# A change to a kernel

A Trainium2 kernel in Tile for eight cores. Each change is traced through the code before it is run; then its result is given, and at the end why.

## The inputs

From the reference program:

~~~python
D_MODEL = 2048
BATCH = 1
SEQ = 512
DEPTH = 1
CHUNK = 64
PLE_DIM = 256
DN_HEADS = 16
DN_HEAD_DIM = 128
DN_WIDTH = DN_HEADS * DN_HEAD_DIM
SHORT_CONV = 4
CONV_CH = D_MODEL
CONV_KERNEL = 31
N_BRANCHES = 2
EPS = 1e-6
IN_SIZES = (3 * DN_WIDTH,
            DN_WIDTH,
            DN_HEADS,
            DN_HEADS,
            2 * CONV_CH,
            CONV_CH,
            N_BRANCHES * D_MODEL)
IN_COLS = sum(IN_SIZES)
kernel_name = "hybrid_gdn_conformer_streaming_block"
_drawn_inputs = setup_float32
def setup_float32(seed: int = 0) -> dict:
    key = jax.random.key(0)
    ks = jax.random.split(key, 24)
    f32 = jnp.float32
    nrm = lambda k, shape, s: jax.random.normal(k, shape, f32) * s
    gain = lambda k, shape: 1.0 + 0.05 * jax.random.normal(k, shape, f32)
    dt = jnp.exp(jax.random.uniform(ks[7], (DEPTH, DN_HEADS), f32, np.log(1e-3), np.log(1e-1)))
    return {
        "x": nrm(ks[0], (BATCH, SEQ, D_MODEL), 1.0),
        "p": nrm(ks[1], (DEPTH, BATCH, SEQ, PLE_DIM), 1.0),
        "g_pre": gain(ks[2], (DEPTH, D_MODEL)),
        "w_in": nrm(ks[3], (DEPTH, D_MODEL, IN_COLS), D_MODEL ** -0.5),
        "b_gate": nrm(ks[4], (DEPTH, N_BRANCHES * D_MODEL), 0.02),
        "w_conv_qkv": nrm(ks[5], (DEPTH, SHORT_CONV, 3 * DN_WIDTH), SHORT_CONV ** -0.5),
        "a_log": jnp.log(jax.random.uniform(ks[6], (DEPTH, DN_HEADS), f32, 1.0, 16.0)),
        "dt_bias": dt + jnp.log(-jnp.expm1(-dt)),
        "g_dn_out": gain(ks[8], (DEPTH, DN_HEAD_DIM)),
        "w_dw": nrm(ks[9], (DEPTH, CONV_KERNEL, CONV_CH), CONV_KERNEL ** -0.5),
        "b_dw": nrm(ks[10], (DEPTH, CONV_CH), 0.02),
        "ln_g": gain(ks[11], (DEPTH, CONV_CH)),
        "ln_b": nrm(ks[12], (DEPTH, CONV_CH), 0.02),
        "w_br_a": nrm(ks[13], (DEPTH, DN_WIDTH, D_MODEL), DN_WIDTH ** -0.5),
        "w_br_b": nrm(ks[14], (DEPTH, CONV_CH, D_MODEL), CONV_CH ** -0.5),
        "w_out": nrm(ks[15], (DEPTH, D_MODEL, D_MODEL), D_MODEL ** -0.5),
        "g_post": gain(ks[16], (DEPTH, D_MODEL)),
        "w_ple_gate": nrm(ks[17], (DEPTH, D_MODEL, D_MODEL), D_MODEL ** -0.5),
        "w_ple_proj": nrm(ks[18], (DEPTH, PLE_DIM, D_MODEL), PLE_DIM ** -0.5),
        "g_ple": gain(ks[19], (DEPTH, D_MODEL)),
    }
def setup_float32(seed=0):
    import zlib
    import numpy as np
    out = dict(_drawn_inputs(seed))
    spreads = {}
    factors = {'b_gate': 8.0, 'b_dw': 4.292, 'ln_g': 3.024, 'ln_b': 8.0}
    for name, (base, spread) in spreads.items():
        noise = np.random.default_rng([zlib.crc32(name.encode()), seed]).standard_normal(out[name].shape)
        drawn = base * np.exp(spread * noise) if base else spread * noise
        out[name] = __import__('jax').numpy.asarray(drawn.astype(out[name].dtype))
    for name, factor in factors.items():
        out[name] = (out[name] * factor).astype(out[name].dtype)
    return out
def setup_inputs():
    return {k: jnp.asarray(v).astype(jnp.bfloat16) for k, v in setup_float32(0).items()}
~~~

## The kernel

This version passes the check below.

~~~python
import numpy as np
import ml_dtypes
from concourse import mybir, bass
import concourse.tile as tile
BF = mybir.dt.bfloat16
F32 = mybir.dt.float32
I32 = mybir.dt.int32
ACTF = mybir.ActivationFunctionType
ALU = mybir.AluOpType
G8 = [list(range(8))]
D = 2048
S = 512
KT = 16
EPS = 1e-6
ALL = ("core_a", "core_b", "hbm")
SEG = dict(q=0, k=2048, v=4096, za=6144, b=8192, a=8208, g1=8224, g2=10272, zb=12320, ga=14368, gb=16416)
def input_shard_spec():
    return {
        "a_log": (None, ALL),
        "dt_bias": (None, ALL),
        "w_dw": (None, None, ALL),
        "b_dw": (None, ALL),
        "ln_g": (None, ALL),
        "ln_b": (None, ALL),
        "w_br_a": (None, None, ALL),
        "w_br_b": (None, None, ALL),
        "w_out": (None, None, ALL),
        "g_post": (None, ALL),
        "w_ple_gate": (None, None, ALL),
        "w_ple_proj": (None, None, ALL),
        "g_ple": (None, ALL),
    }
def _consts():
    i = np.arange(128)
    eye = np.eye(128)
    U = (i[:, None] <= i[None, :]).astype(np.float64)
    Mneg = np.where(i[None, :] < i[:, None], -30000.0, 0.0)
    cols = [eye, U, Mneg]
    for l in range(7):
        B = 1 << l
        first = np.array([c for c in range(128) if (c // B) % 2 == 0])
        m = np.zeros((128, 64))
        for n, c in enumerate(first):
            blk = c // (2 * B)
            rows = np.arange(blk * 2 * B + B, blk * 2 * B + 2 * B)
            m[rows, n] = -1.0
        cols.append(m)
    m = np.zeros((128, 64))
    for n, c in enumerate(range(1, 128, 2)):
        m[c - 1, n] = -1.0
    cols.append(m)
    return np.concatenate(cols, axis=1).astype(ml_dtypes.bfloat16)
def kernel(tc, ins, outs):
    nc = tc.nc
    out = outs[0]
    V, A, PE, PL, SP = nc.vector, nc.scalar, nc.tensor, nc.gpsimd, nc.sync
    ctab = nc.inline_tensor(_consts(), name="ctab")
    NCON = 128 * 3 + 64 * 8
    from contextlib import ExitStack
    es = ExitStack()
    with es:
        P = es.enter_context(tc.sbuf_pool(name="main", bufs=1))
        WP = es.enter_context(tc.sbuf_pool(name="wp", bufs=6))
        dl_cm = tc.sbuf_pool(name="dl", bufs=1)
        DL = dl_cm.__enter__()
        TP = es.enter_context(tc.sbuf_pool(name="tmp", bufs=2, side="right"))
        early_cm = tc.sbuf_pool(name="early", bufs=1, side="right")
        E = early_cm.__enter__()
        PA = es.enter_context(tc.psum_pool(name="pacc", bufs=2))
        PD = es.enter_context(tc.psum_pool(name="pd", bufs=6))
        def acc(name="acc"):
            return PA.tile([128, 512], F32, name=name, tag="acc")
        def pd(shape, dt=F32, name="pd"):
            return PD.tile(shape, dt, name=name, tag="pd")
        pid = nc.sync.partition_id()
        w_in = ins["w_in"]
        vr16 = P.tile([16, 128], BF, name="vr16")
        vr = P.tile([64, 256], BF, name="vr")
        V.memset(vr[:], 0.0)
        con = P.tile([128, NCON], BF, name="con")
        al = P.tile([128, 2], BF, name="al")
        dtb = P.tile([128, 2], BF, name="dtb")
        gple = P.tile([128, 256], BF, name="gple")
        gpo = P.tile([128, 256], BF, name="gpo")
        wab = P.tile([128, KT, 4], BF, name="wab")
        xt = [E.tile([128, D], BF, name=f"x{c}", tag=f"x{c}") for c in range(4)]
        def loadx(c):
            SP.dma_start(out=xt[c][:], in_=ins["x"][0, c * 128:(c + 1) * 128, :])
        def loadw(name):
            t = WP.tile([128, KT, 256], BF, name=f"w_{name}", tag="w")
            SP.dma_start(out=t[:], in_=w_in[0, :, bass.ds(pid * 256 + SEG[name], 256)].rearrange("(k p) c -> p k c", p=128))
            return t
        loadx(0)
        SP.dma_start(out=vr16[:], in_=ins["g_pre"].rearrange("o (k p) -> (o k) p", p=128))
        A.dma_start(out=con[:, 0:128], in_=ctab[:, 0:128])
        loadx(1)
        loadx(2)
        loadx(3)
        PL.dma_start(out=al[:], in_=ins["a_log"][0:1, :].to_broadcast([128, 2]))
        PL.dma_start(out=dtb[:], in_=ins["dt_bias"][0:1, :].to_broadcast([128, 2]))
        W = {}
        W["g2"] = WP.tile([128, KT, 256], BF, name="w_g2", tag="w")
        for z in range(2):
            SP.dma_start(out=W["g2"][:, 8 * z:8 * z + 8, :], in_=w_in[0, z * 1024:(z + 1) * 1024, bass.ds(pid * 256 + SEG["g2"], 256)].rearrange("(k p) c -> p k c", p=128))
        for n in range(3):
            SP.dma_start(out=vr[4 * n:4 * n + 4, :], in_=ins["w_conv_qkv"][0, :, bass.ds(pid * 256 + 2048 * n, 256)])
        SP.dma_start(out=vr[12:14, :], in_=ins["b_gate"].rearrange("o (g c) -> (o g) c", g=2)[:, bass.ds(pid * 256, 256)])
        W["g1"] = loadw("g1")
        with nc.allow_non_contiguous_dma(reason="two columns per core"):
            SP.dma_start(out=wab[:, :, 0:2], in_=w_in[0, :, bass.ds(pid * 2 + SEG["b"], 2)].rearrange("(k p) c -> p k c", p=128))
            SP.dma_start(out=wab[:, :, 2:4], in_=w_in[0, :, bass.ds(pid * 2 + SEG["a"], 2)].rearrange("(k p) c -> p k c", p=128))
        PL.dma_start(out=vr[17:18, 0:128], in_=ins["g_dn_out"][:, :])
        PL.dma_start(out=vr[18:49, :], in_=ins["w_dw"][0, :, :])
        PL.dma_start(out=vr[14:15, :], in_=ins["b_dw"][:, :])
        PL.dma_start(out=vr[15:16, :], in_=ins["ln_g"][:, :])
        PL.dma_start(out=vr[16:17, :], in_=ins["ln_b"][:, :])
        PL.dma_start(out=gpo[:], in_=ins["g_post"][0:1, :].to_broadcast([128, 256]))
        PL.dma_start(out=gple[:], in_=ins["g_ple"][0:1, :].to_broadcast([128, 256]))
        PL.dma_start(out=con[:, 128:], in_=ctab[:, 128:])
        for nm in ("q", "k", "v"):
            W[nm] = loadw(nm)
        I_ = con[:, 0:128]
        U_ = con[:, 128:256]
        MN = con[:, 256:384]
        mneg = [con[:, 384 + 64 * l:384 + 64 * (l + 1)] for l in range(7)]
        mU0 = con[:, 384 + 448:384 + 512]
        st_own = P.tile([128, 8], F32, name="st_own")
        ub_own = P.tile([128, 2, S], BF, name="ub_own")
        oa_own = [P.tile([128, 2, 128], BF, name=f"oao{c}") for c in range(4)]
        mx_own = [P.tile([128, 2, 128], BF, name=f"mxo{c}") for c in range(4)]
        x1_own = [P.tile([128, 2, 128], BF, name=f"x1n{c}") for c in range(4)]
        s2_own = [P.tile([128, 1], F32, name=f"s2o{c}") for c in range(4)]
        s3_own = [P.tile([128, 1], F32, name=f"s3o{c}") for c in range(4)]
        fo_own = [P.tile([128, 256], BF, name=f"foo{c}") for c in range(4)]
        cc = {}
        def open_cc(tiles):
            cm = tc.collective(replica_groups=G8, shared_outs=[t[:] for t in tiles], sems=len(tiles))
            x = cm.__enter__()
            cc["cm"], cc["x"] = cm, x
            cc["sem"] = {id(t): x.sems[n] for n, t in enumerate(tiles)}
        def close_cc():
            cc["cm"].__exit__(None, None, None)
        def gather(dst, src):
            d, s = dst[:], src[:]
            if len(s.shape) == 3:
                d = d.rearrange("p r a b -> p r (a b)")
                s = s.rearrange("p a b -> p (a b)")
            ccx, sem = cc["x"], cc["sem"][id(dst)]
            d2 = d
            if len(d.shape) == 2:
                d2 = d.rearrange("p (r f) -> p r f", r=8)
            inc = ccx.remote_dma_broadcast_einops(d2, s, remote_sem=sem, repeat="R p f -> S p R f")
            ccx.wait_inc(sem, inc, acquire=[dst[:]])
        ones = P.tile([128, 1], BF, name="ones")
        V.memset(ones[:], 1.0)
        A.preload_act_table_set("natural_log_exp_and_others")
        gv = P.tile([128, 16], F32, name="gv")
        cv = P.tile([128, 2, 64], F32, name="cv")
        wz = E.tile([128, 512], BF, name="wz")
        V.memset(wz[:], 0.0)
        pw = acc("warm")
        def warm(n):
            for _ in range(n):
                w_ = PE.matmul(pw[:], lhsT=wz[:, 0:128], rhs=wz[:], start=True, stop=True)
            return w_
        warm(8)
        ssx = P.tile([128, 4, 2], F32, name="ssx")
        rx = P.tile([128, 4], F32, name="rx")
        hT = P.tile([128, KT, S], BF, name="hT")
        epsc = P.tile([128, 1], F32, name="epsc")
        V.memset(epsc[:], EPS)
        HX = 1344
        def after(i, j):
            tc.add_manual_dep(i.ins, j.ins.name, mybir.DependencyInfo(mybir.DependencyClass.NoSync, mybir.DependencyReason.DATA), reason="engine order")
        dgs = {}
        so = {"pe": [], "v": [], "a": []}
        xs_ = {}
        def xstat(c):
            junk = E.tile([128, D], BF, name="junk", tag="junk", bufs=1)
            sq_ = A.activation(out=junk[:, 0:HX], in_=xt[c][:, 0:HX], func=ACTF.Square, accum_out=ssx[:, c, 0:1])
            st_ = V.scalar_tensor_tensor(out=junk[:, HX:], in0=xt[c][:, HX:], scalar=1.0, in1=xt[c][:, HX:], op0=ALU.mult, op1=ALU.mult, accum_out=ssx[:, c, 1:2])
            ad_ = V.tensor_tensor(out=ssx[:, c, 0:1], in0=ssx[:, c, 0:1], in1=ssx[:, c, 1:2], op=ALU.add)
            lnv = TP.tile([128, 1], F32, name="lnv")
            ln_ = A.activation(out=lnv[:], in_=ssx[:, c, 0:1], func=ACTF.Ln, scale=1.0 / D, bias=epsc[:])
            ex_ = A.activation(out=rx[:, c:c + 1], in_=lnv[:], func=ACTF.Exp, scale=-0.5)
            dg = TP.tile([128, 128], BF, name="dg")
            dg_ = V.tensor_scalar(out=dg[:], in0=I_, scalar1=rx[:, c:c + 1], scalar2=None, op0=ALU.mult)
            dgs[c] = dg
            xs_[c] = dict(sq=sq_, st=st_, ad=ad_, ln=ln_, ex=ex_, dg=dg_, T=[], pe=[], cp=[])
        def xtrans(c):
            cs = slice(c * 128, (c + 1) * 128)
            for g in range(4):
                ps = pd([128, 4, 128])
                for k in range(4):
                    kt = g * 4 + k
                    xs_[c]["pe"].append(PE.matmul(ps[:, k, :], lhsT=xt[c][:, kt * 128:(kt + 1) * 128], rhs=dgs[c][:], start=True, stop=True))
                if g != 3:
                    xs_[c]["T"].append(V.tensor_tensor(out=hT[:, g * 4:g * 4 + 4, cs], in0=ps[:], in1=gv[:, g * 4:g * 4 + 4].unsqueeze(2).to_broadcast([128, 4, 128]), op=ALU.mult))
                else:
                    for k in range(4):
                        kt = g * 4 + k
                        xs_[c]["cp"].append(A.activation(out=hT[:, kt, cs], in_=ps[:, k, :], func=ACTF.Copy, scale=gv[:, kt:kt + 1]))
            return xs_[c]["T"][-1]
        psg2 = {}
        def ghalf(nm, hf, z):
            if z == 0:
                psg2[nm, hf] = acc() if nm == "g2" else pd([128, 512])
            zs_ = slice(z * 256, z * 256 + 256)
            for kt in range(KT):
                so["pe"].append(PE.matmul(psg2[nm, hf][:, zs_], lhsT=W[nm][:, kt, hf * 128:(hf + 1) * 128], rhs=hT[:, kt, zs_], start=(kt == 0), stop=(kt == KT - 1)))
        xstat(0)
        pt = pd([128, 16], BF)
        so["pe"].append(PE.transpose(pt[:], vr16[:], con[0:16, 0:16]))
        so["pe"].append(warm(4))
        gv_ = V.tensor_copy(out=gv[:], in_=pt[:])
        xstat(1)
        xtrans(0)
        so["pe"] += xs_[0]["pe"]
        so["pe"].append(warm(3))
        xstat(2)
        xtrans(1)
        so["pe"] += xs_[1]["pe"]
        so["pe"].append(warm(8))
        xstat(3)
        xtrans(2)
        so["pe"] += xs_[2]["pe"]
        ghalf("g2", 0, 0)
        ht_i = xtrans(3)
        so["pe"] += xs_[3]["pe"]
        ghalf("g2", 1, 0)
        ghalf("g1", 0, 0)
        ghalf("g2", 0, 1)
        NSO = len(so["pe"])
        x_ = xs_
        so["v"] = [x_[0]["st"], x_[0]["ad"], gv_, x_[0]["dg"]]
        for c in range(1, 4):
            so["v"] += [x_[c]["st"], x_[c]["ad"], x_[c - 1]["T"][0], x_[c]["dg"], x_[c - 1]["T"][1], x_[c - 1]["T"][2]]
        so["v"] += x_[3]["T"]
        so["a"] = [x_[0]["sq"], x_[0]["ln"], x_[0]["ex"]]
        for c in range(1, 4):
            so["a"] += [x_[c]["sq"], x_[c]["ln"], x_[c]["ex"]] + x_[c - 1]["cp"]
        so["a"] += x_[3]["cp"]
        for eng in so:
            for p_, n_ in zip(so[eng][:-1], so[eng][1:]):
                after(n_, p_)
        ld0 = A.preload_act_table_set("exp_and_others")
        after(ld0, x_[3]["ex"])
        ths = []
        def gth(hf):
            th = E.tile([128, S], BF, name=f"th{hf}")
            th_ = A.activation(out=th[:], in_=psg2["g2", hf][:], func=ACTF.Tanh, scale=0.5)
            after(th_, ld0)
            ths.append(th)
            return th_
        gth(0)
        for hf in range(2):
            pt = pd([128, 64], BF)
            PE.transpose(pt[:], vr[:, hf * 128:(hf + 1) * 128], con[0:64, 0:64])
            after(V.tensor_copy(out=cv[:, hf, :], in_=pt[:]), ht_i)
        hbg = P.tile([128, 2, 2], F32, name="hbg")
        V.tensor_scalar(out=hbg[:], in0=cv[:, :, 12:14], scalar1=0.5, scalar2=None, op0=ALU.mult)
        hdw = P.tile([128, 2, 32], F32, name="hdw")
        V.tensor_scalar(out=hdw[:, :, 0:31], in0=cv[:, :, 18:49], scalar1=0.5, scalar2=None, op0=ALU.mult)
        V.tensor_copy(out=hdw[:, :, 31:32], in_=cv[:, :, 14:15])
        ghalf("g1", 0, 1)
        ghalf("g2", 1, 1)
        for p_, n_ in zip(so["pe"][NSO - 1:-1], so["pe"][NSO:]):
            after(n_, p_)
        th_ = gth(1)
        ld = A.preload_act_table_set("natural_log_exp_and_others")
        after(ld, th_)
        mml = []
        def proj(w, hf, halves=False):
            ps = acc()
            for z in ((0, 256), (256, 512)) if halves else ((0, 512),):
                mml.clear()
                for kt in range(KT):
                    mml.append(PE.matmul(ps[:, z[0]:z[1]], lhsT=w[:, kt, hf * 128:(hf + 1) * 128], rhs=hT[:, kt, z[0]:z[1]], start=(kt == 0), stop=(kt == KT - 1)))
            return ps
        cdiag = [E.tile([128, 12, 128], BF, name=f"cdiag{n}", tag=f"x{n}") for n in range(2)]
        for hf in range(2):
            for s_ in (1, 0, 2):
                for tp in range(4):
                    col = cv[:, hf, 4 * s_ + tp:4 * s_ + tp + 1]
                    PL.tensor_scalar(out=cdiag[hf][:, s_ * 4 + tp, :], in0=I_, scalar1=col, scalar2=None, op0=ALU.mult)
        KC = 31
        upad = DL.tile([128, 2, S + 32], BF, name="upad")
        PL.memset(upad[:, :, 0:32], 0.0)
        uc = DL.tile([128, 2, S], F32, name="uc")
        ucb = DL.tile([128, 2, S], BF, name="ucb")
        def glu(hf):
            ps1 = psg2["g1", 0] if hf == 0 else proj(W["g1"], hf)
            return V.scalar_tensor_tensor(out=upad[:, hf, 32:], in0=ths[hf][:], scalar=1.0, in1=ps1[:], op0=ALU.add, op1=ALU.mult)
        glu(0)
        psab = pd([128, 4, 4])
        for c in range(4):
            for kt in range(KT):
                PE.matmul(psab[:, c, :], lhsT=hT[:, kt, c * 128:(c + 1) * 128], rhs=wab[:, kt, :], start=(kt == 0), stop=(kt == KT - 1))
        ab = P.tile([128, 4, 4], F32, name="ab")
        V.tensor_copy(out=ab[:], in_=psab[:])
        alf = P.tile([128, 2], F32, name="alf")
        after(A.activation(out=alf[:], in_=al[:], func=ACTF.Exp), ld)
        dtf = P.tile([128, 2], F32, name="dtf")
        after(V.tensor_copy(out=dtf[:], in_=dtb[:]), ht_i)
        beta = P.tile([128, 8], F32, name="beta")
        gb_ = P.tile([128, 8], BF, name="gb_")
        eb = P.tile([128, 8], F32, name="eb")
        ya_ = P.tile([128, 8], F32, name="ya_")
        for h in range(2):
            after(A.activation(out=eb[:, 4 * h:4 * h + 4], in_=ab[:, :, h], func=ACTF.Exp, scale=-1.0), ld)
            V.tensor_scalar(out=ya_[:, 4 * h:4 * h + 4], in0=ab[:, :, 2 + h], scalar1=dtf[:, h:h + 1], scalar2=None, op0=ALU.add)
        V.tensor_scalar(out=eb[:], in0=eb[:], scalar1=1.0, scalar2=None, op0=ALU.add)
        V.reciprocal(out=beta[:], in_=eb[:])
        na = P.tile([128, 8], F32, name="na")
        V.scalar_tensor_tensor(out=na[:], in0=ya_[:], scalar=-1.0, in1=ya_[:], op0=ALU.mult, op1=ALU.min)
        sp = P.tile([128, 8], F32, name="sp")
        after(A.activation(out=sp[:], in_=na[:], func=ACTF.Exp), ld)
        A.activation(out=sp[:], in_=sp[:], func=ACTF.Ln, bias=1.0)
        V.scalar_tensor_tensor(out=sp[:], in0=ya_[:], scalar=0.0, in1=sp[:], op0=ALU.max, op1=ALU.add)
        aneg = V.tensor_scalar(out=alf[:], in0=alf[:], scalar1=-1.0, scalar2=None, op0=ALU.mult)
        after(aneg, ht_i)
        for h in range(2):
            V.tensor_scalar(out=gb_[:, 4 * h:4 * h + 4], in0=sp[:, 4 * h:4 * h + 4], scalar1=alf[:, h:h + 1], scalar2=None, op0=ALU.mult)
        onesb = ones[:, 0:1].to_broadcast([128, 128])
        psg = pd([128, 16])
        PE.matmul(psg[:, 0:8], lhsT=U_, rhs=gb_[:], start=True, stop=True)
        PE.matmul(psg[:, 8:16], lhsT=onesb, rhs=gb_[:], start=True, stop=True)
        gc = P.tile([128, 16], F32, name="gc")
        V.tensor_copy(out=gc[:], in_=psg[:])
        ngc = P.tile([128, 8], F32, name="ngc")
        V.tensor_scalar(out=ngc[:], in0=gc[:, 0:8], scalar1=-1.0, scalar2=None, op0=ALU.mult)
        glm = P.tile([128, 8], F32, name="glm")
        V.tensor_tensor(out=glm[:], in0=gc[:, 8:16], in1=gc[:, 0:8], op=ALU.subtract)
        eg = P.tile([128, 8], F32, name="eg")
        after(A.activation(out=eg[:], in_=gc[:, 0:8], func=ACTF.Exp), ld)
        egl = P.tile([128, 8], F32, name="egl")
        after(A.activation(out=egl[:], in_=gc[:, 8:16], func=ACTF.Exp), ld)
        eke = P.tile([128, 8], F32, name="eke")
        after(A.activation(out=eke[:], in_=glm[:], func=ACTF.Exp), ld)
        DT = DL.tile([128, 8, 128], BF, name="DT")
        bDT = DL.tile([128, 8, 128], BF, name="bDT")
        Eg = DL.tile([128, 2, S], BF, name="Eg")
        last_exp = None
        for h in range(2):
            ps1 = pd([128, 4, 128])
            for c in range(4):
                gbc = gb_[:, 4 * h + c:4 * h + c + 1].to_broadcast([128, 128])
                PE.matmul(ps1[:, c, :], lhsT=gbc, rhs=U_, start=True, stop=True)
            after(A.activation(out=Eg[:, h, :], in_=ps1[:].rearrange("p c t -> p (c t)"), func=ACTF.Exp), ld)
            ps2 = pd([128, 4, 128])
            for c in range(4):
                gbc = gb_[:, 4 * h + c:4 * h + c + 1].to_broadcast([128, 128])
                PE.matmul(ps2[:, c, :], lhsT=gbc, rhs=U_, start=True, stop=False)
                PE.matmul(ps2[:, c, :], lhsT=I_, rhs=MN, start=False, stop=True)
            for c in range(4):
                m = 4 * h + c
                last_exp = A.activation(out=DT[:, m, :], in_=ps2[:, c, :], func=ACTF.Exp, bias=ngc[:, m:m + 1])
                after(last_exp, ld)
                V.tensor_scalar(out=bDT[:, m, :], in0=DT[:, m, :], scalar1=beta[:, m:m + 1], scalar2=None, op0=ALU.mult)
        def rsqrt(out_, x, n, tag, E_=None):
            e = E_ or V
            y = TP.tile([128, n], F32, name="rs_y", tag=f"rsy{tag}")
            t = TP.tile([128, n], F32, name="rs_t", tag=f"rst{tag}")
            V.tensor_scalar(out=t[:].bitcast(I32), in0=x.bitcast(I32), scalar1=1, scalar2=None, op0=ALU.logical_shift_right)
            V.tensor_scalar(out=y[:].bitcast(I32), in0=t[:].bitcast(I32), scalar1=-1.0, scalar2=float(0x5f3759df), op0=ALU.mult, op1=ALU.add)
            for it in range(2):
                dst = out_ if it == 1 else y[:]
                if e is V:
                    V.scalar_tensor_tensor(out=t[:], in0=y[:], scalar=-0.5, in1=y[:], op0=ALU.mult, op1=ALU.mult)
                    V.tensor_tensor(out=t[:], in0=t[:], in1=x, op=ALU.mult)
                    last = V.scalar_tensor_tensor(out=dst, in0=t[:], scalar=1.5, in1=y[:], op0=ALU.add, op1=ALU.mult)
                else:
                    e.tensor_tensor(out=t[:], in0=y[:], in1=y[:], op=ALU.mult)
                    e.tensor_tensor(out=t[:], in0=t[:], in1=x, op=ALU.mult)
                    e.tensor_scalar(out=t[:], in0=t[:], scalar1=-0.5, scalar2=1.5, op0=ALU.mult, op1=ALU.add)
                    last = e.tensor_tensor(out=dst, in0=t[:], in1=y[:], op=ALU.mult)
            return last
        glu(1)
        ssn = P.tile([128, 16], F32, name="ssn")
        rn = P.tile([128, 16], F32, name="rn")
        rnb = P.tile([128, 16], BF, name="rnb")
        hd = [dict() for _ in range(2)]
        qkvT = {}
        Xs, Ys, Ns, QKs = [], [], [], []
        for h in range(2):
            X = DL.tile([128, 4, 128], BF, name=f"X{h}")
            Y = DL.tile([128, 4, 128], BF, name=f"Y{h}")
            for c in range(4):
                PL.tensor_copy(out=X[:, c, :], in_=I_)
                PL.tensor_copy(out=Y[:, c, :], in_=I_)
            Xs.append(X)
            Ys.append(Y)
        def qkvproj(s, nm, hf):
            ps = proj(W[nm], hf)
            pad = E.tile([128, S + 4], BF, name="pad", tag="pad", bufs=3)
            PL.memset(pad[:, 0:4], 0.0)
            A.activation(out=pad[:, 4:], in_=ps[:], func=ACTF.Copy)
            pc = pd([128, S])
            for tp in range(4):
                PE.matmul(pc[:], lhsT=cdiag[hf][:, s * 4 + tp, :], rhs=pad[:, 1 + tp:1 + tp + S], start=(tp == 0), stop=(tp == 3))
            t = DL.tile([128, S], BF, name=f"{nm}T{hf}", tag=f"r{nm}{hf}")
            after(A.activation(out=t[:], in_=pc[:], func=ACTF.Silu), last_exp)
            qkvT[nm, hf] = t
        psbs = []
        def front(h):
            pss = pd([128, 8])
            for qi, nm in enumerate(("q", "k")):
                sq = DL.tile([128, S], BF, name="sq", tag="sq", bufs=2)
                A.activation(out=sq[:], in_=qkvT[nm, h][:], func=ACTF.Square)
                for c in range(4):
                    PE.matmul(pss[:, qi * 4 + c:qi * 4 + c + 1], lhsT=sq[:, c * 128:(c + 1) * 128], rhs=ones[:], start=True, stop=True)
            sn_i = V.tensor_scalar(out=ssn[:, 8 * h:8 * h + 8], in0=pss[:], scalar1=EPS, scalar2=None, op0=ALU.add)
            rsqrt(rn[:, 8 * h:8 * h + 8], ssn[:, 8 * h:8 * h + 8], 8, f"n{h}", PL)
            PL.tensor_scalar(out=rnb[:, 8 * h:8 * h + 4], in0=rn[:, 8 * h:8 * h + 4], scalar1=128.0 ** -0.5, scalar2=None, op0=ALU.mult)
            rn_i = PL.tensor_copy(out=rnb[:, 8 * h + 4:8 * h + 8], in_=rn[:, 8 * h + 4:8 * h + 8])
            for qi, nm in ((1, "k"), (0, "q")):
                psb = pd([128, 4, 128])
                for c in range(4):
                    j = 8 * h + 4 * qi + c
                    bm_ = PE.matmul(psb[:, c, :], lhsT=rnb[:, j:j + 1].to_broadcast([128, 128]), rhs=I_, start=True, stop=True)
                    if qi == 1 and c == 0:
                        psbs.append(bm_)
                t = DL.tile([128, S], BF, name=f"{nm}n{h}")
                V.tensor_tensor(out=t[:], in0=qkvT[nm, h][:], in1=psb[:].rearrange("p c t -> p (c t)"), op=ALU.mult)
                hd[h][nm] = t
            kn, qn = hd[h]["k"], hd[h]["q"]
            psG = pd([128, 4, 128])
            for c in range(4):
                cs = slice(c * 128, (c + 1) * 128)
                PE.matmul(psG[:, c, :], lhsT=kn[:, cs], rhs=kn[:, cs], start=True, stop=True)
            N = DL.tile([128, 4, 128], BF, name=f"N{h}")
            V.tensor_tensor(out=N[:], in0=bDT[:, 4 * h:4 * h + 4, :], in1=psG[:], op=ALU.mult)
            Ns.append(N)
            return sn_i, rn_i
        def qkmat(h):
            kn, qn = hd[h]["k"], hd[h]["q"]
            psQ = pd([128, 4, 128])
            for c in range(4):
                cs = slice(c * 128, (c + 1) * 128)
                PE.matmul(psQ[:, c, :], lhsT=kn[:, cs], rhs=qn[:, cs], start=True, stop=True)
            QK = DL.tile([128, 4, 128], BF, name=f"QK{h}", tag=f"rq{h}")
            V.tensor_tensor(out=QK[:], in0=DT[:, 4 * h:4 * h + 4, :], in1=psQ[:], op=ALU.mult)
            qd = DL.tile([128, S], BF, name=f"qd{h}", tag=f"rk{h}")
            V.tensor_tensor(out=qd[:], in0=qn[:], in1=Eg[:, h, :], op=ALU.mult)
            hd[h]["qd"] = qd
            QKs.append(QK)
        pins = []
        for h in range(2):
            qkvproj(1, "k", h)
            qkvproj(0, "q", h)
            if h == 1:
                mq = list(mml)
            pins.append(front(h))
        for h in range(2):
            qkvproj(2, "v", h)
        after(psbs[1], mml[12])
        after(psbs[0], mq[12])
        early_cm.__exit__(None, None, None)
        g1_cm = tc.sbuf_pool(name="g1", bufs=1, side="right", reuse_waits="tile")
        GP = g1_cm.__enter__()
        st_all = GP.tile([128, 8, 8], F32, name="st_all")
        ub_all = GP.tile([128, 8, 2, S], BF, name="ub_all")
        oa_all = [GP.tile([128, 8, 2, 128], BF, name=f"oaa{c}") for c in range(4)]
        open_cc([st_all, ub_all] + oa_all)
        W["zb"] = loadw("zb")
        W["za"] = loadw("za")
        W["ga"] = loadw("ga")
        W["gb"] = loadw("gb")
        def loadw2(name):
            t = WP.tile([128, KT, 256], BF, name=f"w_{name}", tag="w")
            SP.dma_start(out=t[:], in_=ins[name][0].rearrange("(k p) c -> p k c", p=128))
            return t
        wbra = loadw2("w_br_a")
        wbrb = loadw2("w_br_b")
        wout = loadw2("w_out")
        wpg = loadw2("w_ple_gate")
        wpp = P.tile([128, 2, 256], BF, name="wpp")
        SP.dma_start(out=wpp[:], in_=ins["w_ple_proj"][0].rearrange("(k p) c -> p k c", p=128))
        pT_in = DL.tile([128, 4, 256], BF, name="pin")
        SP.dma_start(out=pT_in[:], in_=ins["p"][0, 0].rearrange("(c p) f -> p c f", p=128))
        xown = P.tile([128, 4, 256], BF, name="xown")
        SP.dma_start(out=xown[:], in_=ins["x"][0, :, bass.ds(pid * 256, 256)].rearrange("(c p) f -> p c f", p=128))
        def half(t, l, which):
            B = 1 << l
            return t[:].rearrange("p m (n two b) -> p two (m n) b", two=2, b=B)[:, which]
        def halfm(t, m, l, which):
            B = 1 << l
            return t[:, m, :].rearrange("p (n two b) -> p two n b", two=2, b=B)[:, which]
        def pview(ps, l):
            B = 1 << l
            return ps[:].rearrange("p m (n b) -> p (m n) b", b=B)
        for h in range(2):
            N, X, Y = Ns[h], Xs[h], Ys[h]
            psL = pd([128, 4, 64])
            for m in range(4):
                PE.matmul(psL[:, m, :], lhsT=N[:, m, :], rhs=con[:, 0:128:2], start=True, stop=True)
            z0 = DL.tile([128, 4, 64], BF, name="z0", tag="z0", bufs=2)
            V.tensor_tensor(out=z0[:], in0=psL[:], in1=mneg[0].unsqueeze(1).to_broadcast([128, 4, 64]), op=ALU.mult)
            Ye = Y[:, :, 0::2]
            V.tensor_tensor(out=Ye, in0=Ye, in1=z0[:], op=ALU.add)
            x0 = DL.tile([128, 4, 64], BF, name="x0t", tag="z0", bufs=2)
            V.tensor_tensor(out=x0[:], in0=N[:, :, 1::2], in1=mU0.unsqueeze(1).to_broadcast([128, 4, 64]), op=ALU.mult)
            Xo = X[:, :, 1::2]
            V.tensor_tensor(out=Xo, in0=Xo, in1=x0[:], op=ALU.add)
        def level(l):
            B = 1 << l
            nb = 64 // B
            Zl, pz = [], []
            for h in range(2):
                Z = DL.tile([128, 4, 128], BF, name="Z", tag="Z", bufs=4)
                PL.memset(Z[:], 0.0)
                Zl.append(Z)
                psZ = pd([128, 4, 64])
                for m in range(4):
                    PE.matmul(psZ[:, m, :], lhsT=Ns[h][:, m, :], rhs=halfm(Ys[h], m, l, 0), start=True, stop=True)
                pz.append(psZ)
            for h in range(2):
                Z, psZ = Zl[h], pz[h]
                V.tensor_tensor(
                    out=half(Z, l, 0) if l == 6 else Z[:].rearrange("p m (n two b) -> p two m n b", two=2, b=B)[:, 0],
                    in0=psZ[:] if l == 6 else psZ[:].rearrange("p m (n b) -> p m n b", b=B),
                    in1=mneg[l].unsqueeze(1).to_broadcast([128, 4, 64]) if l == 6 else mneg[l].rearrange("p (n b) -> p n b", b=B).unsqueeze(1).to_broadcast([128, 4, nb, B]),
                    op=ALU.mult)
            for h in range(2):
                X, Y, Z = Xs[h], Ys[h], Zl[h]
                if l < 6:
                    psY = pd([128, 4, 64])
                    for m in range(4):
                        PE.matmul(psY[:, m, :], lhsT=I_, rhs=halfm(Y, m, l, 0), start=True, stop=False)
                        PE.matmul(psY[:, m, :], lhsT=X[:, m, :], rhs=halfm(Z, m, l, 0), start=False, stop=True)
                    A.activation(out=half(Y, l, 0), in_=pview(psY, l), func=ACTF.Copy)
                psX = pd([128, 4, 64])
                for m in range(4):
                    PE.matmul(psX[:, m, :], lhsT=Z[:, m, :], rhs=halfm(X, m, l, 1), start=True, stop=True)
                V.tensor_tensor(out=half(X, l, 1), in0=half(X, l, 1), in1=pview(psX, l), op=ALU.add)
        def tok(h):
            kn, vT = hd[h]["k"], qkvT["v", h]
            psk = pd([128, 4, 128], BF)
            psv = pd([128, 4, 128], BF)
            for c in range(4):
                cs = slice(c * 128, (c + 1) * 128)
                PE.transpose(psk[:, c, :], kn[:, cs], I_)
                PE.transpose(psv[:, c, :], vT[:, cs], I_)
            vk = DL.tile([128, 4, 256], BF, name=f"vk{h}")
            Ke = DL.tile([128, 4, 128], BF, name=f"Ke{h}")
            V.tensor_tensor(out=vk[:, :, 0:128], in0=eg[:, 4 * h:4 * h + 4].unsqueeze(2).to_broadcast([128, 4, 128]), in1=psk[:], op=ALU.mult)
            for c in range(3):
                A.activation(out=Ke[:, c, :], in_=psk[:, c, :], func=ACTF.Copy, scale=eke[:, 4 * h + c:4 * h + c + 1])
            A.activation(out=vk[:, :, 128:256], in_=psv[:], func=ACTF.Copy)
            hd[h]["vk"], hd[h]["Ke"] = vk, Ke
        level(1)
        qkmat(0)
        level(2)
        qkmat(1)
        level(3)
        tok(0)
        level(4)
        tok(1)
        level(5)
        level(6)
        zbs = []
        for hf in range(2):
            ps = proj(W["zb"], hf)
            zb = DL.tile([128, S], BF, name=f"zb{hf}")
            A.activation(out=zb[:], in_=ps[:], func=ACTF.Silu)
            zbs.append(zb)
        for h in range(2):
            X, vk = Xs[h], hd[h]["vk"]
            WU = DL.tile([128, 4, 256], BF, name=f"WU{h}")
            for g in range(2):
                ps = pd([128, 2, 256])
                for m in range(2):
                    PE.matmul(ps[:, m, :], lhsT=X[:, 2 * g + m, :], rhs=vk[:, 2 * g + m, :], start=True, stop=True)
                for m in range(2):
                    c = 2 * g + m
                    if g == 0:
                        A.activation(out=WU[:, c, :], in_=ps[:, m, :], func=ACTF.Copy, scale=beta[:, 4 * h + c:4 * h + c + 1])
                    else:
                        V.tensor_scalar(out=WU[:, c, :], in0=ps[:, m, :], scalar1=beta[:, 4 * h + c:4 * h + c + 1], scalar2=None, op0=ALU.mult)
            hd[h]["WU"] = WU
        Ss = [[None] * 4 for _ in range(2)]
        for h in range(2):
            WU, Ke, QK, qd = hd[h]["WU"], hd[h]["Ke"], QKs[h], hd[h]["qd"]
            psq = pd([128, 3, 128])
            for c in range(3):
                PE.matmul(psq[:, c, :], lhsT=Ke[:, c, :], rhs=WU[:, c, 128:256], start=True, stop=True)
            Qs = DL.tile([128, 3, 128], BF, name=f"Qs{h}")
            A.activation(out=Qs[:], in_=psq[:], func=ACTF.Copy)
            psp = pd([128, 2, 128])
            for c in (1, 2):
                PE.matmul(psp[:, c - 1, :], lhsT=WU[:, c, 0:128], rhs=Ke[:, c, :], start=True, stop=True)
            PT = DL.tile([128, 2, 128], BF, name=f"PT{h}")
            for c in (1, 2):
                V.scalar_tensor_tensor(out=PT[:, c - 1, :], in0=I_, scalar=egl[:, 4 * h + c:4 * h + c + 1], in1=psp[:, c - 1, :], op0=ALU.mult, op1=ALU.subtract)
            psr = pd([128, 3, 128])
            for c in (1, 2, 3):
                PE.matmul(psr[:, c - 1, :], lhsT=WU[:, c, 0:128], rhs=QK[:, c, :], start=True, stop=True)
            RT = DL.tile([128, 3, 128], BF, name=f"RT{h}")
            V.tensor_tensor(out=RT[:], in0=qd[:, 128:512].rearrange("p (c t) -> p c t", c=3), in1=psr[:], op=ALU.subtract)
            Ss[h][1] = Qs[:, 0, :]
            hd[h]["RT"], hd[h]["PT"], hd[h]["Qs"] = RT, PT, Qs
        for c in (1, 2):
            for h in range(2):
                PT, Qs = hd[h]["PT"], hd[h]["Qs"]
                pS = pd([128, 128])
                PE.matmul(pS[:], lhsT=PT[:, c - 1, :], rhs=Ss[h][c], start=True, stop=True)
                sn = DL.tile([128, 128], BF, name=f"S{h}_{c}")
                V.tensor_tensor(out=sn[:], in0=Qs[:, c, :], in1=pS[:], op=ALU.add)
                Ss[h][c + 1] = sn[:]
        convs = []
        for hf in range(2):
            convs.append(V.tensor_scalar(out=uc[:, hf, :], in0=upad[:, hf, 2:2 + S], scalar1=hdw[:, hf, 0:1], scalar2=hdw[:, hf, 31:32], op0=ALU.mult, op1=ALU.add))
            for tp in range(1, KC):
                dst = ucb if tp == KC - 1 else uc
                convs.append(V.scalar_tensor_tensor(out=dst[:, hf, :], in0=upad[:, hf, 2 + tp:2 + tp + S], scalar=hdw[:, hf, tp:tp + 1], in1=uc[:, hf, :], op0=ALU.mult, op1=ALU.add))
        pst = pd([128, 8])
        squ = DL.tile([128, 2, S], BF, name="squ", tag="a1")
        for hf in range(2):
            squ_i = A.activation(out=squ[:, hf, :], in_=ucb[:, hf, :], func=ACTF.Square)
        for j, src in ((0, ucb), (1, squ)):
            for c in range(4):
                for hf in range(2):
                    pst_i = PE.matmul(pst[:, j * 4 + c:j * 4 + c + 1], lhsT=src[:, hf, c * 128:(c + 1) * 128], rhs=ones[:], start=(hf == 0), stop=(hf == 1))
        V.tensor_copy(out=st_own[:], in_=pst[:])
        gather(st_all, st_own)
        stt = P.tile([128, 8], F32, name="stt")
        PL.tensor_tensor(out=st_all[:, 0:4, :], in0=st_all[:, 0:4, :], in1=st_all[:, 4:8, :], op=ALU.add)
        PL.tensor_tensor(out=st_all[:, 0:2, :], in0=st_all[:, 0:2, :], in1=st_all[:, 2:4, :], op=ALU.add)
        PL.tensor_tensor(out=stt[:], in0=st_all[:, 0, :], in1=st_all[:, 1, :], op=ALU.add)
        PL.tensor_scalar(out=stt[:], in0=stt[:], scalar1=1.0 / D, scalar2=None, op0=ALU.mult)
        var = P.tile([128, 4], F32, name="var")
        PL.tensor_tensor(out=var[:], in0=stt[:, 0:4], in1=stt[:, 0:4], op=ALU.mult)
        PL.tensor_tensor(out=var[:], in0=stt[:, 4:8], in1=var[:], op=ALU.subtract)
        PL.tensor_scalar(out=var[:], in0=var[:], scalar1=0.0, scalar2=EPS, op0=ALU.max, op1=ALU.add)
        lnr = P.tile([128, 8], F32, name="lnr")
        rsqrt(lnr[:, 0:4], var[:], 4, "ln", PL)
        PL.tensor_scalar(out=stt[:, 0:4], in0=stt[:, 0:4], scalar1=-1.0, scalar2=None, op0=ALU.mult)
        PL.tensor_tensor(out=lnr[:, 4:8], in0=stt[:, 0:4], in1=lnr[:, 0:4], op=ALU.mult)
        lnh = P.tile([128, 2, 8], BF, name="lnh")
        PL.tensor_copy(out=lnh[:, 0, :], in_=lnr[:])
        ln_i = PL.tensor_tensor(out=lnh[:, 1, :], in0=lnr[:], in1=lnh[:, 0, :], op=ALU.subtract)
        pTT = DL.tile([128, 2, S], BF, name="pTT")
        for k in range(2):
            ps = pd([128, 4, 128], BF)
            for c in range(4):
                PE.transpose(ps[:, c, :], pT_in[:, c, k * 128:(k + 1) * 128], I_)
            A.activation(out=pTT[:, k, :], in_=ps[:].rearrange("p c t -> p (c t)"), func=ACTF.Copy)
        zs = []
        for h in range(2):
            ps = proj(W["za"], h)
            zt = P.tile([128, S], BF, name=f"zs{h}")
            A.activation(out=zt[:], in_=ps[:], func=ACTF.Silu)
            zs.append(zt)
        eh = P.tile([128, 4, 256], BF, name="eh")
        for g in range(2):
            ps = pd([128, 2, 256])
            for m in range(2):
                c = 2 * g + m
                for k in range(2):
                    PE.matmul(ps[:, m, :], lhsT=pTT[:, k, c * 128:(c + 1) * 128], rhs=wpp[:, k, :], start=(k == 0), stop=(k == 1))
            A.activation(out=eh[:, 2 * g:2 * g + 2, :], in_=ps[:], func=ACTF.Copy)
        pss = pd([128, 8])
        t1s = []
        for c in range(4):
            cs = slice(c * 128, (c + 1) * 128)
            pso = pd([128, 2, 128])
            for h in range(2):
                WU, QK = hd[h]["WU"], QKs[h]
                PE.matmul(pso[:, h, :], lhsT=WU[:, c, 128:256], rhs=QK[:, c, :], start=True, stop=(c == 0))
                if c > 0:
                    PE.matmul(pso[:, h, :], lhsT=Ss[h][c], rhs=hd[h]["RT"][:, c - 1, :], start=False, stop=True)
            sqo = DL.tile([128, 2, 128], BF, name="sqo", tag="sqo", bufs=2)
            A.activation(out=sqo[:], in_=pso[:], func=ACTF.Square)
            t1 = DL.tile([128, 2, 128], BF, name=f"t1_{c}")
            for h in range(2):
                PE.matmul(pss[:, 2 * c + h:2 * c + h + 1], lhsT=sqo[:, h, :], rhs=ones[:], start=True, stop=True)
                V.scalar_tensor_tensor(out=t1[:, h, :], in0=pso[:, h, :], scalar=cv[:, 0, 17:18], in1=zs[h][:, cs], op0=ALU.mult, op1=ALU.mult)
            t1s.append(t1)
        ms = TP.tile([128, 8], F32, name="ms", tag="ms")
        V.tensor_scalar(out=ms[:], in0=pss[:], scalar1=1.0 / 128, scalar2=EPS, op0=ALU.mult, op1=ALU.add)
        rob = TP.tile([128, 8], BF, name="rob", tag="rob")
        rsqrt(rob[:], ms[:], 8, "o")
        for c in range(4):
            psb = pd([128, 2, 128])
            for h in range(2):
                PE.matmul(psb[:, h, :], lhsT=rob[:, 2 * c + h:2 * c + h + 1].to_broadcast([128, 128]), rhs=I_, start=True, stop=True)
            oa_i = V.tensor_tensor(out=oa_own[c][:], in0=t1s[c][:], in1=psb[:], op=ALU.mult)
            after(oa_i, ln_i)
            gather(oa_all[c], oa_own[c])
        psA = pd([128, 4, 128])
        psB = pd([128, 4, 128])
        for o, pp in ((0, psA), (4, psB)):
            for c in range(4):
                for z in range(2):
                    psB_i = PE.matmul(pp[:, c, :], lhsT=lnh[:, z, o + c:o + c + 1].to_broadcast([128, 128]), rhs=I_, start=(z == 0), stop=(z == 1))
        for hf in range(2):
            zb = zbs[hf]
            a1 = DL.tile([128, S], F32, name="a1", tag="a1", bufs=1)
            V.tensor_tensor(out=a1[:], in0=ucb[:, hf, :], in1=psA[:].rearrange("p c t -> p (c t)"), op=ALU.mult)
            V.tensor_tensor(out=a1[:], in0=a1[:], in1=psB[:].rearrange("p c t -> p (c t)"), op=ALU.add)
            a2 = DL.tile([128, S], BF, name="a2", tag="a2", bufs=2)
            a2_i = A.activation(out=a2[:], in_=a1[:], func=ACTF.Silu, scale=cv[:, hf, 15:16], bias=cv[:, hf, 16:17])
            V.tensor_tensor(out=ub_own[:, hf, :], in0=a2[:], in1=zb[:], op=ALU.mult)
        gather(ub_all, ub_own)
        tg = {}
        gprev = []
        for gi, nm in ((0, "ga"), (1, "gb")):
            for hf in range(2):
                ps = proj(W[nm], hf)
                if nm == "gb" and hf == 1:
                    after(mml[2], psB_i)
                if nm == "ga" and hf == 1:
                    after(mml[12], pst_i)
                if gprev:
                    after(mml[0], gprev[-1])
                gprev.append(mml[-1])
                t = P.tile([128, S], BF, name=f"t{nm}{hf}")
                gi_last = A.activation(out=t[:], in_=ps[:], func=ACTF.Tanh, scale=0.5, bias=hbg[:, hf, gi:gi + 1])
                if nm == "ga" and hf == 1:
                    after(gi_last, squ_i)
                if nm == "gb" and hf == 1:
                    after(gi_last, a2_i)
                tg[gi, hf] = t
        ld6 = A.preload_act_table_set("natural_log_exp_and_others")
        after(ld6, gi_last)
        after(ld6, a2_i)
        m1 = P.tile([128, 4, 2, 128], BF, name="m1")
        for c in range(4):
            cs = slice(c * 128, (c + 1) * 128)
            psa = pd([128, 2, 128])
            for hf in range(2):
                for kt in range(KT):
                    bra_i = PE.matmul(psa[:, hf, :], lhsT=wbra[:, kt, hf * 128:(hf + 1) * 128], rhs=oa_all[c][:, kt // 2, kt % 2, :], start=(kt == 0), stop=(kt == KT - 1))
                    if c == 0 and hf == 0 and kt == 0:
                        after(bra_i, gprev[-1])
            for hf in range(2):
                V.scalar_tensor_tensor(out=m1[:, c, hf, :], in0=tg[0, hf][:, cs], scalar=1.0, in1=psa[:, hf, :], op0=ALU.add, op1=ALU.mult)
        close_cc()
        dl_cm.__exit__(None, None, None)
        LP = es.enter_context(tc.sbuf_pool(name="late", bufs=1, reuse_waits="tile"))
        mx_all = [LP.tile([128, 8, 2, 128], BF, name=f"mxa{c}") for c in range(4)]
        x1_all = [LP.tile([128, 8, 2, 128], BF, name=f"x1a{c}") for c in range(4)]
        s2_all = [LP.tile([128, 8, 1], F32, name=f"s2a{c}") for c in range(4)]
        s3_all = [LP.tile([128, 8, 1], F32, name=f"s3a{c}") for c in range(4)]
        fo_all = [LP.tile([128, 8, 256], BF, name=f"foa{c}") for c in range(4)]
        open_cc(mx_all + x1_all + s2_all + s3_all + fo_all)
        for c in range(4):
            cs = slice(c * 128, (c + 1) * 128)
            psb = pd([128, 2, 128])
            for hf in range(2):
                for kt in range(KT):
                    PE.matmul(psb[:, hf, :], lhsT=wbrb[:, kt, hf * 128:(hf + 1) * 128], rhs=ub_all[:, kt // 2, kt % 2, cs], start=(kt == 0), stop=(kt == KT - 1))
            m2 = LP.tile([128, 2, 128], F32, name="m2", tag="m2", bufs=2)
            for hf in range(2):
                V.scalar_tensor_tensor(out=m2[:, hf, :], in0=tg[1, hf][:, cs], scalar=1.0, in1=psb[:, hf, :], op0=ALU.add, op1=ALU.mult)
                V.tensor_tensor(out=mx_own[c][:, hf, :], in0=m2[:, hf, :], in1=m1[:, c, hf, :], op=ALU.add)
            gather(mx_all[c], mx_own[c])
        r2 = P.tile([128, 4], F32, name="r2")
        r3 = P.tile([128, 4], F32, name="r3")
        order = {"pe": [], "v": [], "a": []}
        def seq(eng, first, last=None):
            order[eng].append((first, last if last is not None else first))
        wps, mgT, x1o, x1b, pgs, sgs, oms = {}, {}, {}, {}, {}, {}, {}
        def gemm(dst, src, w, c, k0, k1):
            for kt in range(k0, k1):
                i_ = PE.matmul(dst[:], lhsT=src[c][:, kt // 2, kt % 2, :], rhs=w[:, kt, :], start=(kt == 0), stop=(kt == KT - 1))
                if kt == k0:
                    f_ = i_
            seq("pe", f_, i_)
        def WO(c, k0, k1):
            if k0 == 0:
                wps[c] = pd([128, 256])
            gemm(wps[c], mx_all, wout, c, k0, k1)
            if k1 < KT:
                return
            jk = LP.tile([128, 256], BF, name="jk", tag="jk", bufs=2)
            seq("a", A.activation(out=jk[:], in_=wps[c][:], func=ACTF.Square, scale=0.5, accum_out=s2_own[c][:]))
            gather(s2_all[c], s2_own[c])
            mgT[c] = LP.tile([128, 256], BF, name=f"mgT{c}")
            seq("v", V.scalar_tensor_tensor(out=mgT[c][:], in0=wps[c][:], scalar=0.5, in1=gpo[:], op0=ALU.mult, op1=ALU.mult))
        def rs(dst, src, tag):
            t = TP.tile([128, 1], F32, name="fr", tag=f"fr{tag}")
            seq("v", V.tensor_reduce(out=t[:], in_=src[:].rearrange("p r s -> p s r"), axis=mybir.AxisListType.X, op=ALU.add))
            a_ = A.activation(out=t[:], in_=t[:], func=ACTF.Ln, scale=1.0 / D, bias=epsc[:])
            seq("a", a_, A.activation(out=dst, in_=t[:], func=ACTF.Exp, scale=-0.5))
        def R2(c):
            rs(r2[:, c:c + 1], s2_all[c], "r2")
            x1b[c] = LP.tile([128, 256], BF, name="x1b", tag="x1b", bufs=2)
            seq("v", V.scalar_tensor_tensor(out=x1b[c][:], in0=mgT[c][:], scalar=r2[:, c:c + 1], in1=xown[:, c, :], op0=ALU.mult, op1=ALU.add))
            x1o[c] = LP.tile([128, 256], F32, name=f"x1o{c}")
            seq("v", V.scalar_tensor_tensor(out=x1o[c][:], in0=mgT[c][:], scalar=r2[:, c:c + 1], in1=xown[:, c, :], op0=ALU.mult, op1=ALU.add))
        def X1(c):
            pm = pd([128, 2, 128], BF)
            for hf in range(2):
                i_ = PE.transpose(pm[:, hf, :], x1b[c][:, hf * 128:(hf + 1) * 128], I_)
                if hf == 0:
                    f_ = i_
            seq("pe", f_, i_)
            seq("a", A.activation(out=x1_own[c][:], in_=pm[:], func=ACTF.Copy))
            gather(x1_all[c], x1_own[c])
        def PMM(c, k0, k1):
            if k0 == 0:
                pgs[c] = pd([128, 256])
            gemm(pgs[c], x1_all, wpg, c, k0, k1)
        def SG1(c):
            om = LP.tile([128, 256], F32, name="om", tag="om", bufs=2)
            oms[c] = om
            f_ = A.activation(out=om[:], in_=pgs[c][:], func=ACTF.Exp, scale=-1.0)
            A.activation(out=om[:], in_=om[:], func=ACTF.Ln, bias=1.0)
            seq("a", f_, A.activation(out=om[:], in_=om[:], func=ACTF.Exp, scale=-1.0))
        def SE(c):
            seq("v", V.tensor_tensor(out=oms[c][:], in0=oms[c][:], in1=eh[:, c, :], op=ALU.mult))
        def SQ3(c):
            jk = LP.tile([128, 256], BF, name="jk", tag="jk", bufs=2)
            seq("a", A.activation(out=jk[:], in_=oms[c][:], func=ACTF.Square, accum_out=s3_own[c][:]))
            gather(s3_all[c], s3_own[c])
        def GP(c):
            sgs[c] = LP.tile([128, 256], F32, name=f"sg{c}")
            seq("v", V.tensor_tensor(out=sgs[c][:], in0=oms[c][:], in1=gple[:], op=ALU.mult))
        def R3(c):
            rs(r3[:, c:c + 1], s3_all[c], "r3")
        def FO(c):
            seq("v", V.scalar_tensor_tensor(out=fo_own[c][:], in0=sgs[c][:], scalar=r3[:, c:c + 1], in1=x1o[c][:], op0=ALU.mult, op1=ALU.add))
        def FOG(c):
            gather(fo_all[c], fo_own[c])
            SP.dma_start(out=out[0, c * 128:(c + 1) * 128, :], in_=fo_all[c][:].rearrange("p r f -> p (r f)"))
        KS = 6
        WO(0, 0, KT)
        R2(0)
        WO(1, 0, KT)
        WO(2, 0, KS)
        X1(0)
        R2(1)
        WO(2, KS, KT)
        WO(3, 0, KS)
        X1(1)
        R2(2)
        WO(3, KS, KT)
        PMM(0, 0, KS)
        X1(2)
        R2(3)
        PMM(0, KS, KT)
        SG1(0)
        PMM(1, 0, KS)
        X1(3)
        SE(0)
        SQ3(0)
        GP(0)
        PMM(1, KS, KT)
        for c in range(1, 4):
            SG1(c)
            R3(c - 1)
            SE(c)
            SQ3(c)
            FO(c - 1)
            FOG(c - 1)
            GP(c)
            if c < 3:
                PMM(c + 1, 0, KT)
        R3(3)
        FO(3)
        FOG(3)
        for eng in order:
            o = order[eng]
            for (f0, l0), (f1, l1) in zip(o[:-1], o[1:]):
                after(f1, l0)
        close_cc()
        g1_cm.__exit__(None, None, None)
~~~

## The check

Each version is built for the chip and then run in the instruction-level simulator with its race detector on. The run must end, and the outputs must be finite and agree with the reference within bounds. A version can fail by a data race, a semaphore race, a deadlock, NaN or inf, wrong values, a read of memory that it has not written, or a refusal by the build. The simulator fills memory that was never written with NaN and refuses most reads of bytes that still belong to an earlier tile. Tile gives a tile its slot at its first write; tiles of one tag take their slots in the order in which the code first writes them, while other ready work may be reordered; a deadlock over slots is found when the kernel is built.

## Change 1, to the kernel above

~~~diff
--- before.py
+++ after.py
@@ -2,6 +2,7 @@
 import ml_dtypes
 from concourse import mybir, bass
 import concourse.tile as tile
+from concourse.libnrt import PhysicalAddress, get_dma_mask_from_physical, logical_to_physical_core_id
 BF = mybir.dt.bfloat16
 F32 = mybir.dt.float32
 I32 = mybir.dt.int32
@@ -743,6 +744,8 @@
         s2_all = [LP.tile([128, 8, 1], F32, name=f"s2a{c}") for c in range(4)]
         s3_all = [LP.tile([128, 8, 1], F32, name=f"s3a{c}") for c in range(4)]
         fo_all = [LP.tile([128, 8, 256], BF, name=f"foa{c}") for c in range(4)]
+        for c in range(4):
+            V.memset(fo_all[c][:].bitcast(F32), 0.0)
         open_cc(mx_all + x1_all + s2_all + s3_all + fo_all)
         for c in range(4):
             cs = slice(c * 128, (c + 1) * 128)
@@ -821,8 +824,18 @@
             rs(r3[:, c:c + 1], s3_all[c], "r3")
         def FO(c):
             seq("v", V.scalar_tensor_tensor(out=fo_own[c][:], in0=sgs[c][:], scalar=r3[:, c:c + 1], in1=x1o[c][:], op0=ALU.mult, op1=ALU.add))
+        def to_rank0(dst, src):
+            ccx, sem = cc["x"], cc["sem"][id(dst)]
+            for arm in tc.SwitchCoreId([mybir.EngineType.Pool], n=128):
+                me = arm.logical % 8
+                phys = [logical_to_physical_core_id(arm.logical - me + r, 0, trn_type="TRN2") for r in range(8)]
+                masks = [get_dma_mask_from_physical(p_, phys[0]) for p_ in phys]
+                pa = PhysicalAddress.from_phys(phys[0])
+                ccx.remote_dma_fused([bass.RemoteDMATransfer(dma_engine_mask=masks[me], srcs=[src[:]], dsts=[bass.Dst(dst[:, me, :], rid=pa.rid, pnc=pa.pnc, write_sem=sem.sem)])])
+                if me == 0:
+                    ccx.wait_inc(sem, sum(bin(m_).count("1") for m_ in masks), acquire=[dst[:]])
         def FOG(c):
-            gather(fo_all[c], fo_own[c])
+            to_rank0(fo_all[c], fo_own[c])
             SP.dma_start(out=out[0, c * 128:(c + 1) * 128, :], in_=fo_all[c][:].rearrange("p r f -> p (r f)"))
         KS = 6
         WO(0, 0, KT)
~~~

### Trace

1. Hunks in order.
 - Import: three names from `concourse.libnrt`; no buffer is touched.
 - After the `fo_all` allocation: four `V.memset(fo_all[c][:].bitcast(F32), 0.0)` before `open_cc`. They touch the late-pool tiles `foa0..3`, each [128, 8, 256] BF, viewed as F32.
 - `to_rank0(dst, src)`: a 128-arm switch on the Pool engine. It uses the collective semaphore of `fo_all[c]`, `dst[:, me, :]`, per-peer DMA masks, and a wait in arms with `me == 0` only.
 - `FOG`: `gather(fo_all[c], fo_own[c])` becomes `to_rank0(fo_all[c], fo_own[c])`; the store to `out` is unchanged.

2. Memset operand. One `fo_all[c]` row is 8*256*2 = 4096 bytes. As F32 that is [128, 8, 128], a whole number of words. The destination is SBUF and the engine is VectorE, which may write it. The tile starts on at least a 4-byte boundary, since SBUF tiles are padded to 32-byte units per partition. The zero bit pattern is the same in bf16. No new tile is created, so space is unchanged. Legal.

3. Slot and earlier owner. Question: does the memset touch bytes still owned by the `dl` pool? `LP` is opened with `reuse_waits="tile"` after `dl_cm.__exit__`, so a first write waits for the earlier tiles' releases. Readers of the `dl` tiles, such as `t1s`, `zbs` and `ucb`, are all written in the code before `close_cc()`, and none of them waits for a late tile. VectorE can therefore wait there without a cycle. Closed by `reuse_waits="tile"` and the absence of later `DL` reads.

4. Memset against remote writes on rank 0. Question: can rank 3's data reach rank 0's `fo_all[0]` and then be overwritten by zeros? The memset is traced before `open_cc(mx_all + x1_all + s2_all + s3_all + fo_all)`, which names these tiles as `shared_outs`. A peer's final transfer also depends on data: FO(0) needs r3 from `gather(s3_all[0], ...)`, whose wait needs an increment from every rank, rank 0 included. Rank 0 issues that increment inside the same collective, after its own chain of VectorE operations. How the collective publishes readiness is not printed. The memset's place before `open_cc` is the right one, and no line shows it disordered.

5. Names in `to_rank0`. `cc["sem"][id(dst)]` is keyed for every tile passed to `open_cc`, and `fo_all` is in that list. `cc["x"]` is the second collective at call time. `FOG` looks up `to_rank0` after its definition. `arm.logical % 8` gives `me`. For arm 5, me = 5 and `arm.logical - me` = 0, so `phys` covers logical cores 0 to 7. For arm 127, me = 7 and the base is 120. `G8` has one group of ranks 0 to 7. The names resolve in the printed text; the signatures in the library are not printed.

6. Shapes of the transfer. `srcs=[src[:]]` is `fo_own[c]`, [128, 256] BF. `dst[:, me, :]` is [128, 256] BF, at byte offset me*512 in each partition. For me = 0 this is bytes 0..511, for me = 4 bytes 2048..2559, and for me = 7 bytes 3584..4095. The eight writes on rank 0 are disjoint and cover the tile. The order agrees with the old `"R p f -> S p R f"` layout and with the store's `p r f -> p (r f)`.

7. Semaphore count. Each sender `r` uses `masks[r]`, and rank 0 waits for the sum of the popcounts of all eight masks. If each engine named in a mask posts one increment, the count matches exactly. The Trainium skill's DMA engine page says that each participating engine's last descriptor is a strongly ordered +1 write, which lands after that engine's data; this supports a per-engine count. It also warns that intermediate values do not say which bytes have landed, but here the wait asks for the whole sum. Each `fo_all[c]` has its own semaphore, so the four calls do not share one.

8. Wait in several arms. The arms with me = 0 are 0, 8, 16, up to 120, which is 16 arms, each with a `wait_inc`. Question: does the builder accumulate the expected value over arms that never run together? The code of `wait_inc` is not printed. On an eight-core run with logical cores 0 to 7 the live arm is the first one, so nothing precedes it in trace order for that semaphore. No hang follows from the printed lines.

9. Ordering of the store. On rank 0 the `acquire=[dst[:]]` marks the tile as written by the wait, and the `SP.dma_start` that reads `fo_all[c][:]` follows it. On ranks 1 to 7 no wait is traced in the executed arm; the read sees only the local memset. No peer writes those ranks' tiles, because every destination names `phys[0]`. No data race follows there, and no unwritten read, because of the memset.

10. Values on each rank. For c = 0, rank 0 stores the eight 256-column slices, a full row of 2048. Rank 1 executes arm 1: it sends `fo_own[0]` into rank 0's bytes 512..1023 and, the memset apart, never writes its own `fo_all[0]`. Then `SP.dma_start(out=out[0, 0:128, :], in_=fo_all[0]...)` stores 2048 zeros per row. A middle trip, c = 2, and the last, c = 3 in `FOG(3)`, do the same for rows 256..383 and 384..511. Ranks 1 to 7 thus finish with an all-zero `out`. Previously every core finished with the complete result, since `gather` broadcast to all.

11. Is a zero output acceptable? The final line is y = x1 plus a normalised term, with x drawn at unit spread, so the reference is far from zero. The check says that the outputs must agree with the reference. The kernel has an input shard spec and no printed output spec that hands only rank 0's copy to the comparison. Whether the comparison reads one core or all is not printed. Read as written, seven of eight outputs are finite and wrong. If only rank 0 is compared, this finding vanishes.

12. Remaining places. `order` no longer involves anything new: the `seq` entries cover PE, V and A, while the switch is on Pool. Pool's earlier gathers are traced first, and `FOG(c-1)` follows `SQ3(c)`, so no later gather is needed by an earlier switch. No cycle is visible. `fo_own[c]` is written once per c, so a send still in flight is not overwritten.

13. Weighing. Rank 0's path is consistent: disjoint slices, a matching sum, a wait before the store. Certain on every schedule is that ranks 1 to 7 store zeros. Finite wrong values are the likeliest failure; a pass remains quite possible if only the first core's output is compared. The switch's construction is a smaller, unseen risk.

Verdict before the run: it gives wrong values (chance of passing: 45 in 100).

### Result

The version passed the check.

## Why change 1 passed

A near version read memory that it had not written, or went out of bounds:

~~~text
concourse.bass_interp.WorkerFailure: Worker process crashed during simulation: 2 (exit code 1), 3 (exit code 1), 5 (exit code 1), 6 (exit code 1), 7 (exit code 1), 8 (exit code 1)
Worker 2 raised RuntimeError: Attempt to read data for sbuf tensor foa0_1993 (id: 232) accessed memory that's potentially conflicting with
- pin_1005 (line 480, id: 144)
- z0_1025 (line 498, id: 148)
- x0t_1028 (line 502, id: 149)
- Z_1275 (line 511, 
~~~

From that version to this one:

~~~diff
--- before.py
+++ after.py
@@ -745,4 +745,6 @@
         s3_all = [LP.tile([128, 8, 1], F32, name=f"s3a{c}") for c in range(4)]
         fo_all = [LP.tile([128, 8, 256], BF, name=f"foa{c}") for c in range(4)]
+        for c in range(4):
+            V.memset(fo_all[c][:].bitcast(F32), 0.0)
         open_cc(mx_all + x1_all + s2_all + s3_all + fo_all)
         for c in range(4):
~~~

The easiest place to break was the store that every rank executes: `SP.dma_start(out=out[0, c * 128:(c + 1) * 128, :], in_=fo_all[c][:]...)`. `to_rank0` sends only to `phys[0]`, so on ranks 1 to 7 nothing else fills `fo_all[c]`. The near version lacked only the memset and crashed in workers 2, 3, 5, 6, 7 and 8. The part of the message that is printed is worker 2's: it read `foa0` over bytes of `pin`, `z0`, `x0t` and `Z`, all `dl` tiles. `V.memset(fo_all[c][:].bitcast(F32), 0.0)` is the local write that takes those bytes over; that comes from the message and the one differing hunk. It stands before `open_cc(...)`, which lists these tiles as `shared_outs`. How the collective keeps peers' writes behind it is not printed, but the race detector reported nothing there.

Ranks 1 to 7 do not hang either. Only arms with `me == 0` announce a count. Where arms announce different totals on one semaphore, the join pads the others up to the largest, and the store after the join waits for that. On rank 0 the store waits for the sum of mask bits, and the eight `dst[:, me, :]` slices fill the tile.

Ranks 1 to 7 then store zeros, so the comparison likely takes rank 0's output alone. The rule for that is not printed; the pass implies it. A chip run: not run.

The trace in hindsight. Step 11's "Read as written, seven of eight outputs are finite and wrong." holds for the values: the zeros are real. They are a failure only if the `out` of a core other than rank 0 is compared, and the same step admits that this is not printed. The false step is the weighing in step 13: it rightly called the zeros certain, but the verdict of wrong values rested on that open condition. The printed code shows a deliberate gather to one core: `phys[0]`, a wait only under `if me == 0`, and a zero fill for the rest. It does not print which core is compared.

Step 9 was incomplete: no wait is traced in the arms of ranks 1 to 7, as it says, but the store stands after the join, so it waits there for the padded count. Step 8 asked about totals over arms without reaching that rule. Step 7's increment count per mask bit was an assumption that the pass supports. Step 9's remark that the memset prevents an unwritten read was right.

To carry over. When a broadcast becomes a send to one core, check what every other core still reads: each needs a local first write of the buffer, and its reads must not wait for a count that never comes. Keep wrong data on the other cores apart from a failure until it is known whose output is compared.
